# A change to a kernel

A Trainium2 kernel in raw Bass. Each change is traced through the code before it is run; then its result is given, and at the end why.

## The inputs

From the reference program:

~~~python
D_MODEL = 1024
BATCH = 1
SEQ = 256
DEPTH = 2
N_MEM = 256
EPS = 1e-6
NEG_INF = -1e30
MOBA_HEADS = 8
MOBA_HEAD_DIM = 64
MOBA_WIDTH = MOBA_HEADS * MOBA_HEAD_DIM
MOBA_BLOCK = 256
MOBA_TOPK = 3
MOBA_Q_CHUNK = 32
ROPE_THETA = 10000.0
SSM_WIDTH = 512
SSM_GROUP = 16
SSM_GROUPS = SSM_WIDTH // SSM_GROUP
SSM_STATE = 64
DT_MIN = 1e-3
DT_MAX = 1e-1
GDN_HEADS = 4
GDN_HEAD_DIM = 128
GDN_WIDTH = GDN_HEADS * GDN_HEAD_DIM
GDN_CONV = 4
GDN_CHUNK = 64
XA_HEADS = 4
XA_HEAD_DIM = 128
XA_WIDTH = XA_HEADS * XA_HEAD_DIM
D_FF = 2816
N_EXPERTS = 8
TOP_K = 2
N_DENSE = (DEPTH + 1) // 2
N_MOE = DEPTH // 2
N_BRANCH = 3
IN_SIZES = (MOBA_WIDTH, MOBA_WIDTH, MOBA_WIDTH,
            SSM_WIDTH,
            GDN_WIDTH, GDN_WIDTH, GDN_WIDTH,
            GDN_HEADS, GDN_HEADS,
            GDN_WIDTH,
            D_MODEL, D_MODEL, D_MODEL)
D_IN = 3 * MOBA_WIDTH + SSM_WIDTH + 4 * GDN_WIDTH + 2 * GDN_HEADS + N_BRANCH * D_MODEL
~~~

The reference program's inputs, by name, type and shape:

~~~text
x: float32 [1, 256, 1024]
mem: float32 [1, 256, 1024]
positions: int32 [1, 256]
norm_mix: float32 [2, 1024]
w_in: float32 [2, 1024, 7176]
ssm_a_re: float32 [2, 32, 64]
ssm_a_im: float32 [2, 32, 64]
ssm_log_dt: float32 [2, 32]
ssm_b_re: float32 [2, 32, 64, 16]
ssm_b_im: float32 [2, 32, 64, 16]
ssm_c_re: float32 [2, 32, 16, 64]
ssm_c_im: float32 [2, 32, 16, 64]
ssm_d: float32 [2, 512]
ssm_w_glu: float32 [2, 512, 2048]
gdn_conv: float32 [2, 4, 1536]
gdn_a_log: float32 [2, 4]
gdn_dt_bias: float32 [2, 4]
gdn_norm: float32 [2, 128]
w_up_moba: float32 [2, 512, 1024]
w_up_gdn: float32 [2, 512, 1024]
w_out: float32 [2, 1024, 1024]
norm_xa: float32 [2, 1024]
norm_mem: float32 [2, 1024]
xa_wq: float32 [2, 1024, 512]
xa_wk: float32 [2, 1024, 512]
xa_wv: float32 [2, 1024, 512]
xa_wo: float32 [2, 512, 1024]
norm_ffn: float32 [2, 1024]
ffn_w_gate: float32 [1, 1024, 2816]
ffn_w_up: float32 [1, 1024, 2816]
ffn_w_down: float32 [1, 2816, 1024]
moe_w_router: float32 [1, 1024, 8]
moe_w_gate: float32 [1, 8, 1024, 2816]
moe_w_up: float32 [1, 8, 1024, 2816]
moe_w_down: float32 [1, 8, 2816, 1024]
norm_final: float32 [1024]
~~~

## The kernel

This version passes the check below. Parts that the changes do not touch are left out, as marked.

~~~python
import math
from contextlib import ExitStack
import concourse.bass as bass
from concourse import mybir
def hybrid_trunk(nc: bass.Bass, x_d, mem_d, positions_d, norm_mix_d, w_in_d, a_re_d, a_im_d, log_dt_d,
                 b_re_d, b_im_d, c_re_d, c_im_d, ssm_d_d, w_glu_d, conv_d, a_log_d, dt_bias_d,
                 gdn_norm_d, w_up_moba_d, w_up_gdn_d, w_out_d, norm_xa_d, norm_mem_d, wq_d, wk_d, wv_d,
                 wo_d, norm_ffn_d, ffn_gate_d, ffn_up_d, ffn_down_d, router_d, moe_gate_d, moe_up_d,
                 moe_down_d, norm_final_d, out_d):
    F32 = mybir.dt.float32
    I32 = mybir.dt.int32
    ALU = mybir.AluOpType
    ACT = mybir.ActivationFunctionType
    AX = mybir.AxisListType
    P = 128
    SEQ, D = x_d.shape[1], x_d.shape[2]
    DEPTH = w_in_d.shape[0]
    NT = SEQ // P
    KD = D // P
    W = w_up_moba_d.shape[1]
    KW = W // P
    EPS = 1e-6
    NEG = -1e30
    MH, MD = 8, 64
    GH, GD, GL = 4, 128, 64
    NCHUNK = SEQ // GL
    XH, XD = 4, 128
# ... lines 28 to 30 left out
    FC = 256
    NCH = D_FF // FC
# ... lines 33 to 40 left out
    NSLOT = 3
# ... lines 42 to 66 left out
    U_U, U_Q, U_CONV = 0, 1, 11
    U_GLU, U_UPM, U_WK, U_WV, U_UPG, U_OUT, U_WQ, U_WO = 14, 16, 17, 18, 19, 20, 22, 23
# ... lines 69 to 90 left out
    with ctx:
# ... lines 92 to 99 left out
        class Region:
            def __init__(self, buf, end):
                self.buf, self.at, self.end = buf, 0, end
            def take(self, *shape):
                n = int(math.prod(shape))
                v = self.buf[:, self.at:self.at + n]
                self.at += n
                assert self.at <= self.end, (self.at, self.end)
                if len(shape) > 1:
                    names = "abcd"[:len(shape)]
                    v = v.rearrange(f"p ({' '.join(names)}) -> p {' '.join(names)}",
                                    **{n_: s for n_, s in zip(names, shape)})
                return v
# ... lines 113 to 115 left out
        hT = sb("hT", [P, KD, SEQ])
# ... lines 117 to 125 left out
        PH = 11776
        phase_at = next_at()
        phase = sb("phase", [P, PH])
# ... lines 129 to 136 left out
        ones = sb("ones", [P, P])
# ... lines 138 to 144 left out
        before = sb("before", [P, P])
# ... lines 146 to 159 left out
        NG = DEPTH * KD
        gain_mix, gain_xa, gain_mem, gain_ffn = (params[:, i * NG:(i + 1) * NG] for i in range(4))
# ... lines 162 to 178 left out
        rstd_diag = gates[:, 1, 2 * D:2 * D + SEQ].rearrange("p (t n) -> p t n", t=NT)
# ... lines 180 to 184 left out
        ang, turns = spare_half(0, 0), spare_half(0, 1)
# ... lines 186 to 214 left out
        o_tok, g_oT = k_tok, kbeg.rearrange("p t h d -> p (t h d)").rearrange("p (k n) -> p k n", k=KW)
# ... lines 216 to 224 left out
        rx = Region(phase, PH)
        xnT = rx.take(KD, SEQ)
        memnT = hT[:, :, :]
# ... lines 228 to 236 stand in the diff
        f_act = [rf.take(FC) for _ in range(NT)]
        rf.take(2 * KD * P + 2 * FC // P * SEQ)
        r_log = rf.take(NT, NE)
        r_max = rf.take(NT, NE)
        r_w = rf.take(NT, 4)
# ... lines 242 to 269 left out
        fx = over("fx", [P, 2, KD, SEQ], phase_at + 4 * op_at)
# ... lines 271 to 278 left out
        HI, LO = 0, 1
        gain_bc = gates[:, :, :].rearrange("p t n -> p (t n)")[:, 5 * D:6 * D]
        B = [ctx.enter_context(nc.psum_tensor(f"bank{i}", [P, 512], F32)) for i in range(8)]
        x_in, mem_in, par_in, tables_in = sem("x_in"), sem("mem_in"), sem("par_in"), sem("tables_in")
        TABLES = 16 * (3 * DEPTH + 2)
        out_done = sem("out_done")
        slot_full = [sem(f"slot_full{s}") for s in range(NSLOT)]
        piece_full = [slot_full[0], slot_full[1], sem("piece_full2"), slot_full[2]]
        split_hi, split_lo, split_used = sem("split_hi"), sem("split_lo"), sem("split_used")
        fx_hi, fx_ready, actT_hi = sem("fx_hi"), sem("fx_ready"), sem("actT_hi")
# ... lines 289 to 292 left out
        norm_sq, norm_ss, norm_h, norm_ps, hT_ready = sem("norm_sq"), sem("norm_ss"), sem("norm_h"), sem("norm_ps"), sem("hT_ready")
        s5_dt, angle_ready, sin_ready, s5_const = sem("s5_dt"), sem("angle_ready"), sem("sin_ready"), sem("s5_const")
        ws_ready, ws_evac = sem("ws_ready"), sem("ws_evac")
# ... lines 296 to 319 left out
        diag_ready, row_rstd_ps = sem("diag_ready"), sem("row_rstd_ps")
        og_ss, og_rs, og_ready, og_ps, og_T = sem("og_ss"), sem("og_rs"), sem("og_ready"), sem("og_ps"), sem("og_T")
        mg_ready, mg_ps, mg_T, wo_ps, wo_used = sem("mg_ready"), sem("mg_ps"), sem("mg_T"), sem("wo_ps"), sem("wo_used")
        memn_ready, xk_ps, xk_sb = sem("memn_ready"), sem("xk_ps"), sem("xk_sb")
# ... lines 324 to 350 left out
        def gu_at(c, i):
            return i if isinstance(c, int) and c == 0 else c * 6 + (i - 2)
        def down_at(c, i):
            return 6 * NCH - 2 + i if isinstance(c, int) and c == NCH - 1 else c * 6 + (8 + i)
        def gu_buf(c, i):
            return i + 2 if isinstance(c, int) and c == 0 else i
# ... lines 357 to 360 left out
        def full_at(l, c, s, e=0):
            return slot_after_chunk(l, e, 0, s) + (c - s) * (48 // NSLOT)
        def fx_before(l):
            return (l + 1) // 2
        def chunks_of_expert(eng, chunk, alone=1):
            for c in range(alone):
                chunk(c, c)
            loops = (NCH - alone) // NSLOT
            with eng.Fori(0, loops) as r:
                for i in range(NSLOT):
                    chunk(r * NSLOT + (alone + i), (alone + i) % NSLOT)
            for c in range(alone + loops * NSLOT, NCH):
                chunk(c, c % NSLOT)
# ... lines 374 to 432 left out
        def _(sp):
            x_v_ = x_d[0].rearrange("(t p) n -> p t n", p=P)
            sp.dma_start(x[:, :, :], x_v_).then_inc(x_in, 16)
            def load(pieces, l, j):
                for src, at, width in pieces:
                    n = src.shape[2]
                    dst = slot(j)[:, 0:4096].rearrange("p (k w) -> p k w", w=width)[:, :, at:at + n]
                    sp.dma_start(dst, src).then_inc(slot_full[j % NSLOT], 16)
            def layer_units(l):
                for j, pieces in enumerate(mixer_units(l)):
                    if j >= NSLOT:
                        sp.wait_ge(*multiplied(l, j - NSLOT))
# ... lines 445 to 447 left out
                    if l == 0 and j == 0:
                        sp.wait_ge(par_in, 16 * 9)
            def dense_chunks(l):
                gate, up, down = (w[l // 2] for w in (ffn_gate_d, ffn_up_d, ffn_down_d))
                gate = gate.rearrange("(k p) (c f) -> c p k f", p=P, f=FC)
                up = up.rearrange("(k p) (c f) -> c p k f", p=P, f=FC)
                down = down.rearrange("(c k p) n -> c p k n", p=P, k=FC // P)
                first = 6 * NCH * experts_before(l)
                def gate_up(c, s):
                    gu = ring[:, s * SLOT:s * SLOT + 4096].rearrange("p (k b f) -> p k b f", b=2, f=FC)
                    sp.dma_start(gu[:, :, 0, :], gate[c]).then_inc(slot_full[s], 16)
                    sp.dma_start(gu[:, :, 1, :], up[c]).then_inc(slot_full[s], 16)
                def down_(c, s):
                    sp.dma_start(ring[:, s * SLOT + 4096:(s + 1) * SLOT].rearrange("p (k n) -> p k n", n=D),
                                 down[c]).then_inc(slot_full[s], 16)
                def step(c, s):
                    i = isinstance(c, int)
                    if i and c + 1 < NSLOT:
                        sp.wait_ge(*multiplied(l, NUNIT - NSLOT + c + 1))
                    elif not i or c + 1 < NCH:
                        sp.wait_ge(split_lo, gu_at(c + 1 - NSLOT, 3) + (first + 1))
                    if not i or c + 1 < NCH:
                        gate_up(c + 1, (s + 1) % NSLOT)
                    if not i or c >= NSLOT:
                        sp.wait_ge(split_lo, down_at(c - NSLOT, 1) + (first + 1))
                    down_(c, s)
                sp.wait_ge(*multiplied(l, NUNIT - NSLOT))
# ... lines 475 to 483 left out
            def expert_pieces(l):
                gate, up, down = (w[l // 2] for w in (moe_gate_d, moe_up_d, moe_down_d))
                gate = gate.rearrange("e (k p) f -> e p k f", p=P)
                up = up.rearrange("e (k p) f -> e p k f", p=P)
                down = down.rearrange("e (k p) n -> e p k n", p=P)
                first = 6 * NCH * experts_before(l)
                def place_for(kind, n, c):
                    i = piece_at[kind, n, c]
                    if i >= NPIECE:
                        sp.wait_ge(split_lo, first + piece_end[i - NPIECE])
                    else:
                        sp.wait_ge(*multiplied(l, (U_OUT + 1, U_WQ, U_WQ, U_WO)[i]))
# ... lines 496 to 501 left out
                def one_pass(p):
                    for e in range(NE):
# ... lines 504 to 516 left out
                        sp.dma_start(both[:, :, 1, :], up[e][:, :, NFULL * FW:D_FF]).then_inc(piece_full[s], 16)
# ... lines 518 to 530 left out
        def _(pool):
# ... lines 532 to 539 left out
            link(nc.gpsimd.memset(ident[:, :], 0.0))
            nc.gpsimd.affine_select(out=ident[:, :], in_=ident[:, :], pattern=[[-1, P]], base=0,
# ... lines 542 to 556 stand in the diff
            for j in range(MD // 2):
                nc.gpsimd.memset(inv_freq[:, j:j + 1], THETA ** (-2.0 * j / MD))
# ... lines 559 to 563 left out
            pool.wait_ge(par_in, 16 * 9)
            pool.wait_ge(consts, 2)
            nc.gpsimd.tensor_copy(rows[96:128, 1, :].rearrange("p (g s) -> p g s", g=2),
                                  dtr[96:128, :].unsqueeze(2).to_broadcast([32, 2, 64])).then_inc(consts, 1)
# ... lines 568 to 592 left out
            def angle_table(l, q):
# ... lines 594 to 603 left out
                link(nc.gpsimd.tensor_tensor(ang, ang, s_half, ALU.subtract))
                link(nc.gpsimd.tensor_scalar(s_half, turns, C2, None, ALU.mult))
                link(nc.gpsimd.tensor_tensor(ang, ang, s_half, ALU.subtract))
                nc.gpsimd.tensor_scalar(ang, ang, PI_IN, -PI_IN, ALU.min, ALU.max).then_inc(tab_ang, 1)
            for l in range(DEPTH):
# ... lines 609 to 615 stand in the diff
                for c, w in enumerate((c_re_d, c_im_d)):
                    for h in range(2):
# ... lines 618 to 665 left out
        def _(act):
            chain = [0]
            def link(ins):
# ... lines 669 to 675 stand in the diff
            load_ab(0)
# ... lines 677 to 695 left out
            def evac_norm(n, dst, gain, at, done):
                for b in range(4):
                    act.wait_ge(norm_ps, 4 * n + b + 1)
                    for i in range(2):
                        k = 2 * b + i
                        if gain is None:
                            last = nc.scalar.activation(dst[:, k, :], B[4 + b][:, i * SEQ:(i + 1) * SEQ], ACT.Copy)
# ... lines 703 to 709 stand in the diff
                nc.scalar.activation(split[buf][:, HI, :], raw_group(s, i), ACT.Copy).then_inc(split_hi, 1)
            def piece_hi(kind, n, c, i):
# ... lines 712 to 718 left out
                nc.scalar.activation(split_e[j % NBUF][:, HI, :], ring[:, s * PIECE + i * HGRP:s * PIECE + (i + 1) * HGRP],
                                     ACT.Copy).then_inc(split_hi, 1)
            act.wait_ge(par_ps, 1)
# ... lines 722 to 727 stand in the diff
            halve_rstd(0)
# ... lines 729 to 736 left out
            act.wait_ge(mem_in, 16)
# ... lines 738 to 763 left out
            for l in range(DEPTH):
# ... lines 765 to 828 left out
                for s in range(MH + 2):
                    if s < MH:
                        moba_exp(s)
                        nc.scalar.activation(memnT[:, s, :], memT[:, s, :], ACT.Copy,
                                             scale=gain_mem[:, l * KD + s:l * KD + s + 1]).then_inc(memn_ready, 1)
# ... lines 834 to 839 left out
                def keys_copy(b):
                    act.wait_ge(xk_ps, 6 * l + b + 1)
                    nc.scalar.activation(xkT[:, 2 * b:2 * b + 2, :], B[3 if b else 2][:, :].rearrange("p (c n) -> p c n", n=SEQ),
                                         ACT.Copy).then_inc(xk_sb, 1)
                def values_copy(b):
                    act.wait_ge(xk_ps, 6 * l + 2 + b + 1)
# ... lines 846 to 926 left out
                for t in range(NT):
                    act.wait_ge(og_ps, NT * l + t + 1)
                    nc.scalar.activation(g_oT[:, :, t * P:(t + 1) * P], B[4 + t][:, :].rearrange("p (k n) -> p k n", n=P),
                                         ACT.Copy).then_inc(og_T, 1)
# ... lines 931 to 936 left out
                if l % 2 == 1:
                    act.dma_start(gain_bc, norm_ffn_d[l:l + 1, :].to_broadcast([P, D])).then_inc(gain_in, 16)
# ... lines 939 to 942 left out
                for b in range(2):
                    act.wait_ge(xk_ps, 6 * l + 4 + b + 1)
# ... lines 945 to 963 left out
                def xa_oT(h):
                    act.wait_ge(xs_o, XH * l + h + 1)
                    nc.scalar.activation(x_oT[:, h, :], B[6 + h % 2][:, 0:SEQ], ACT.Copy).then_inc(xs_oT, 1)
# ... lines 967 to 976 left out
                if l % 2 == 0:
                    act.wait_ge(slot_full[0], slot_after_chunk(l, 0, 0, 0))
# ... lines 979 to 984 left out
                if l % 2 == 0:
                    for b in range(4):
                        act.wait_ge(norm_ps, 4 * n + b + 1)
                        for i in range(2):
# ... lines 989 to 995 stand in the diff
                else:
                    evac_norm(n, hT[:, :, :], gain_ffn, l * KD, hT_ready)
# ... lines 998 to 1002 left out
                g0 = 6 * NCH * experts_before(l)
                if l % 2 == 0:
                    def tail(c):
                        for t in range(NT):
                            act.wait_ge(act_tr, c * NT + (base + t + 1))
# ... lines 1008 to 1019 stand in the diff
                        act.wait_ge(split_used, gu_at(c, 3) + (g0 + 1))
                        for t in range(NT):
                            if not (head and l == 0):
# ... lines 1023 to 1030 left out
                else:
                    def take_gathered(n):
                        act.wait_ge(he_ps, n + 1)
                        for b in range(2):
                            nc.scalar.activation(fx_e[n % 2][:, HI, 4 * b:4 * b + 4, :],
                                                 B[6 + b][:, :].rearrange("p (k n) -> p k n", n=P),
                                                 ACT.Copy).then_inc(fx_hi, 1)
                    def take_y(n):
                        act.wait_ge(split_used, g0 + group_at["d", n, NFULL, 0] + 1)
# ... lines 1040 to 1050 left out
                    def gate_tanh_(n, c):
                        w = FW if c < NFULL else FC
                        act.wait_ge(split_used, g0 + group_at["g", n, c, 1] + 1)
# ... lines 1054 to 1096 left out
        def _(dve):
# ... lines 1098 to 1109 left out
            def split_rest(at, buf, s, i):
                dve.wait_ge(split_hi, at + 1)
                V.tensor_tensor(split[buf][:, LO, :], raw_group(s, i), split[buf][:, HI, :].bitcast(F32),
                                ALU.subtract).then_inc(split_lo, 1)
            def piece_lo(kind, n, c, i):
                j, s = group_at[kind, n, c, i], piece_at[kind, n, c] % NPIECE
                dve.wait_ge(split_hi, 6 * NCH * experts_before(DEPTH - 1) + j + 1)
                V.tensor_tensor(split_e[j % NBUF][:, LO, :], ring[:, s * PIECE + i * HGRP:s * PIECE + (i + 1) * HGRP],
                                split_e[j % NBUF][:, HI, :].bitcast(F32), ALU.subtract).then_inc(split_lo, 1)
# ... lines 1119 to 1152 left out
            for l in range(DEPTH):
                dve.wait_ge(norm_ss, (1 + 3 * l if l > 0 else 0) + 1)
                for t in range(NT):
                    V.tensor_scalar(rstd_diag[:, t, :], ident[:, :], rstd[:, t:t + 1], None, ALU.mult).then_inc(diag_ready, 1)
                if l == 0:
                    dve.wait_ge(mem_in, 16)
                    dve.wait_ge(norm_ss, 2)
                    for t in range(NT):
                        V.tensor_scalar(mem_tok[:, t, :], mem_tok[:, t, :], mem_rstd[:, t:t + 1], None, ALU.mult).then_inc(norm_h, 1)
                dve.wait_ge(row_rstd_ps, l + 1)
                link(V.tensor_copy(row_rstd, B[3][:, 0:SEQ]))
                row2 = row_rstd.unsqueeze(1).to_broadcast([P, 2, SEQ])
                def ws_scale(w):
                    for b in range(2):
                        dve.wait_ge(ws_ready, 8 * l + 2 * w + b + 1)
                        src = B[(2 if w == 2 else 0) + b][:, :].rearrange("p (c n) -> p c n", n=SEQ)
# ... lines 1169 to 1187 left out
                for f in range(4):
                    c, t = f // 2, f % 2
                    dve.wait_ge(fill_ready, 20 * l + f + 1)
                    src = B[t][:, :].rearrange("p (h c n) -> p h c n", c=2, n=MD // 2)
# ... lines 1192 to 1407 left out
                for k in range(6):
                    for t in range(NT):
# ... lines 1410 to 1414 left out
                        V.tensor_tensor(v, v, B[4 + t][:, :], ALU.subtract).then_inc(xz_ready, 1)
# ... lines 1416 to 1464 left out
                    V.scalar_tensor_tensor(xs, B[i % 2][:, :], 0.5, xs, ALU.mult, ALU.add).then_inc(wo_used, 1)
# ... lines 1466 to 1495 stand in the diff
                    for t in range(NT):
# ... lines 1497 to 1502 left out
                    V.tensor_tensor(r_w[:, :, 0:1], r_max[:, :, 1:2], r_max[:, :, 0:1], ALU.subtract).then_inc(rl_d, 1)
# ... lines 1504 to 1532 left out
                    def row_indices():
                        row, first, kept = comb_row[:, 0], comb_row[:, 1], comb_row[:, 2]
# ... lines 1535 to 1544 left out
                        link(V.scalar_tensor_tensor(first, first, -float((NE - 1) * P), kept, ALU.add, ALU.mult))
                        link(V.tensor_scalar(first, first, float((NE - 1) * P), None, ALU.add))
                        V.tensor_copy(y_at[:, :, :], first)
                        V.tensor_scalar(half_w[:, :, :], r_w[:, :, 2:4].rearrange("p t i -> p i t"), 0.5, None,
                                        ALU.mult).then_inc(rows_used, 1)
# ... lines 1550 to 1563 stand in the diff
                    def tail(c):
                        for t in range(NT):
                            dve.wait_ge(actT_hi, c * NT + (base + t + 1))
                            V.tensor_tensor(f_actT[:, LO, :, t * P:(t + 1) * P],
                                            B[2 + t][:, 0:2 * P].rearrange("p (k n) -> p k n", n=P),
                                            f_actT[:, HI, :, t * P:(t + 1) * P].bitcast(F32),
# ... lines 1570 to 1580 stand in the diff
                            v = c * NT + (base + t + 1)
                            dve.wait_ge(gu_th, v)
                            V.scalar_tensor_tensor(f_a[t], f_th[t], 1.0, B[t][:, 0:FC], ALU.add, ALU.mult).then_inc(gu_a, 1)
                            dve.wait_ge(gu_a, v)
                            if not (head and l == 0):
# ... lines 1586 to 1592 stand in the diff
                    tail(NCH - 1)
                    dve.wait_ge(split_used, 6 * NCH * (experts_before(l) + 1))
# ... lines 1595 to 1599 left out
                else:
# ... lines 1601 to 1630 left out
                    def gathered_lo(n):
                        for b in range(2):
                            dve.wait_ge(fx_hi, 3 * fx_before(l) + 2 * n + b + 1)
# ... lines 1634 to 1636 left out
                        last.then_inc(fx_ready, 1)
                    def tail_lo(n, c):
                        kt = (FW if c < NFULL else FC) // P
                        dve.wait_ge(actT_hi, base + chunk_at(n, c) + 1)
                        V.tensor_tensor(f_actT_e[:, LO, 0:kt, :], B[3][:, 0:kt * P].rearrange("p (k n) -> p k n", n=P),
                                        f_actT_e[:, HI, 0:kt, :].bitcast(F32), ALU.subtract).then_inc(actT_ready, 1)
# ... lines 1643 to 1647 left out
                    def times_up(n, c):
# ... lines 1649 to 1651 left out
                        dve.wait_ge(split_used, g0 + group_at[last_of_up] + 1)
# ... lines 1653 to 1656 left out
                    g0 = 6 * NCH * experts_before(l)
# ... lines 1658 to 1718 left out
        def _(pe):
            mm = nc.tensor.matmul
# ... lines 1721 to 1734 left out
            pe.wait_ge(par_in, 16 * 9)
            rows = phase[:, 0:3 * P].rearrange("p (a n) -> p a n", a=3)
            tr(B[0][:, 0:P], rows[:, 0, :], ident[:, :])
            tr(B[0][:, P:2 * P], rows[:, 1, :], ident[:, :])
            tr(B[0][:, 2 * P:2 * P + 8], rows[0:8, 2, :], ident[0:8, 0:8]).then_inc(par_ps, 1)
            def transpose_memory():
                pe.wait_ge(norm_h, NT)
                for b in range(4):
                    for i in range(2):
                        for t in range(NT):
                            k = 2 * b + i
                            last = tr(B[4 + b][:, i * SEQ + t * P:i * SEQ + (t + 1) * P],
                                      mem_tok[:, t, k * P:(k + 1) * P], ident[:, :])
# ... lines 1748 to 1760 stand in the diff
                        last.then_inc(ready, 1)
            def tokens_out(bank, src, t, w, kt, n0):
                for k in range(kt):
                    last = mm(B[bank][:, :], src[:, k, t * P:(t + 1) * P], w[:, k, n0:n0 + 512],
                              start=k == 0, stop=k == kt - 1)
                return last
            for l in range(DEPTH):
                n = 1 + 3 * l if l > 0 else 0
                if l > 0:
# ... lines 1770 to 1787 stand in the diff
                def turn_b():
# ... lines 1789 to 1800 left out
                def fill(f):
# ... lines 1802 to 1811 left out
                    tokens_out(t, hT[:, :, :], t, w, KD, 0).then_inc(fill_ready, 1)
# ... lines 1813 to 1825 left out
                def s5_out(g):
# ... lines 1827 to 1832 left out
                    for c in range(2):
                        for j in range(2):
                            a = 32 * (2 * (g % 2) + j)
                            last = mm(B[4 + q % 2][a:a + 32, 0:SEQ], cT[:, c, q, a:a + 32], s5_h[g % 2][:, j, c, :],
                                      start=c == 0, stop=c == 1)
                    last.then_inc(y_read, 1)
# ... lines 1839 to 1845 stand in the diff
                fill(3)
# ... lines 1847 to 1884 left out
                def m_out(h):
# ... lines 1886 to 1894 left out
                    mm(o[ps, P:2 * P], vh[:, 1, :], pT[:, 2 * P:3 * P], start=False, stop=True).then_inc(ms_o, 1)
# ... lines 1896 to 1909 left out
                for s in range(MH + 2):
# ... lines 1911 to 1914 left out
                    if 1 <= s <= MH:
# ... lines 1916 to 1925 stand in the diff
                        last.then_inc(up_ps, 1)
                pe.wait_ge(ms_oT, 4 * (l + 1))
                pe.wait_ge(glu_used, 4 * (l + 1))
                up(U_UPM, m_oT, True, 8 * l)
                def memory_keys(half, bank):
# ... lines 1931 to 1936 left out
                    last.then_inc(xk_ps, 1)
                def memory_values(t, ks):
# ... lines 1939 to 1942 left out
                    if k == KD - 1:
                        last.then_inc(xk_ps, 1)
                pe.wait_ge(ms_exp, MH * (l + 1))
                pe.wait_ge(g_step, l + 1)
                mm(B[3][:, 0:NT * GH], cum_mask[:, :], gstep, start=True, stop=True).then_inc(gc_ps, 1)
                pe.wait_ge(memn_ready, KD * (l + 1))
                arrived(l, U_WK)
                memory_keys(0, 2)
                for i in range(4):
                    pe.wait_ge(cv_sq, 4 * l + i + 1)
                    mm(B[4 + i][:, :], ones[:, :], square_tmp[i], start=True, stop=True).then_inc(cv_ss, 1)
# ... lines 1954 to 2051 left out
                for t in range(NT):
                    pe.wait_ge(og_ready, NT * l + t + 1)
                    for h in range(GH):
                        last = tr(B[4 + t][:, h * P:(h + 1) * P], o_tok[:, t, h, :], ident[:, :])
# ... lines 2056 to 2063 stand in the diff
                for b in range(4):
                    for i in range(2):
# ... lines 2066 to 2070 left out
                for n_ in range(2):
                    arrived(l, U_OUT + n_)
                    w = slot(U_OUT + n_)[:, 0:4096].rearrange("p (k w) -> p k w", w=512)
                    for t in range(NT):
                        if n_ == 1:
                            pe.wait_ge(wo_used, 4 * l + t + 1)
                        tokens_out(t, hT[:, :, :], t, w, KD, 0).then_inc(wo_ps, 1)
                        i = 2 * n_ + t
                        if i > 0:
                            pe.wait_ge(wo_used, 4 * l + i)
# ... lines 2081 to 2089 stand in the diff
                    if h >= 2:
                        pe.wait_ge(xs_exp, n - 1)
                    for t in range(NT):
                        last = mm(B[2 + h % 2][:, t * SEQ:(t + 1) * SEQ], xqT[:, h, t * P:(t + 1) * P], xkT[:, h, :],
# ... lines 2094 to 2121 left out
                pe.wait_ge(xs_oT, XH * (l + 1))
                arrived(l, U_WO)
                w = slot(U_WO)[:, 0:4096].rearrange("p (k w) -> p k w", w=D)
                for i in range(4):
                    if i >= 2:
                        pe.wait_ge(xo_used, 4 * l + i - 1)
                    tokens_out(i % 2, x_oT, i % 2, w, KW, (i // 2) * 512).then_inc(xo_ps, 1)
                    if i > 0:
                        pe.wait_ge(xo_used, 4 * l + i)
# ... lines 2131 to 2137 stand in the diff
                    return mm(bank, a[LO], w[HI], start=False, stop=last_one)
                def gate_up_group(at, c, i, src, banks, tiles):
                    pe.wait_ge(split_lo, at + 1)
                    w = split[gu_buf(c, i)].rearrange("p a (k n) -> p a k n", n=512)
                    for bank, (t0, t1) in zip(banks, tiles):
# ... lines 2143 to 2147 left out
                def down_group(at, c, i, src, banks, tiles, first, last_one):
                    pe.wait_ge(split_lo, at + 1)
                    w = split[down_buf(c, i)]
                    for t, (t0, t1) in enumerate(tiles):
                        for n_ in range(2):
                            last = split_product(banks[n_][t][:, :], [src[:, a, i, t0:t1] for a in (HI, LO)],
                                                 [w[:, a, n_ * 512:(n_ + 1) * 512] for a in (HI, LO)],
                                                 first and i == 0, last_one and i == 1)
                    last.then_inc(split_used, 1)
                if l % 2 == 1:
# ... lines 2158 to 2163 stand in the diff
                base = acts_before(l)
                if l % 2 == 0:
# ... lines 2166 to 2170 left out
                    g0 = 6 * NCH * experts_before(l)
# ... lines 2172 to 2179 left out
                    def down(c, first, last_one):
                        pe.wait_ge(actT_ready, at(c, NT - 1))
                        for i in range(2):
                            down_group(g0 + down_at(c, i), NCH - 1 if last_one else 0, i, f_actT, [[B[4], B[5]], [B[6], B[7]]],
                                       tiles, first, last_one)
                    def chunk(c):
                        if not first_of_all(c):
                            pe.wait_ge(act_ready, at(c, NT - 1) - NT)
                        head = isinstance(c, int) and c == 0
# ... lines 2189 to 2198 stand in the diff
                        chunk(r + 2)
                    flip(NCH - 1)
                    down(NCH - 1, False, True)
                else:
# ... lines 2203 to 2208 left out
                    mm(B[1][:, 2 * NE:3 * NE], ones[:, :], chosen[:, 1, cols], start=False, stop=True).then_inc(rl_ps, 1)
                    g0 = 6 * NCH * experts_before(l)
# ... lines 2211 to 2258 left out
                    def input_group(kind, n, c, i, bank):
                        j = group_at[kind, n, c, i]
                        pe.wait_ge(split_lo, g0 + j + 1)
# ... lines 2262 to 2267 left out
                    def output_groups(n, c):
# ... lines 2269 to 2271 left out
                        for i in range(down_groups(c)):
                            j = group_at["d", n, c, i]
                            pe.wait_ge(split_lo, g0 + j + 1)
# ... lines 2275 to 2281 left out
                    def one_pass(p):
# ... lines 2283 to 2286 left out
                        for e in range(NE):
                            n = n0 + e
                            for c in range(NFULL + 1):
                                full, prev = c < NFULL, (chunk_before(n, c) if (e, c) != (0, 0) else None)
# ... lines 2291 to 2297 stand in the diff
                                    flip(*prev)
# ... lines 2299 to 2338 left out
~~~

## The check

Each version is built for the chip and then run in the instruction-level simulator with its race detector on. The run must end, and the outputs must be finite and agree with the reference within bounds. A version can fail by a data race, a semaphore race, a deadlock, NaN or inf, wrong values, a read of memory that it has not written, or a refusal by the build. The simulator fills memory that was never written with NaN and refuses most reads of bytes that still belong to an earlier tile.

## Change 1, to the kernel above

~~~diff
--- before.py
+++ after.py
@@ -228,9 +228,10 @@
         mem_tok = merged
         xkT = gates[:, 0, 0:D].rearrange("p (h n) -> p h n", h=XH)
         x_v = gates[:, 0, D:2 * D].rearrange("p (m n) -> p m n", m=NT)
-        xqT, x_oT = rx.take(XH, SEQ), rx.take(XH, SEQ)
+        xqT = rx.take(XH, SEQ)
         xp = [rx.take(NT, SEQ) for _ in range(2)]
         xpT = [rx.take(NT, SEQ) for _ in range(2)]
+        x_oT = rx.take(XH, SEQ)
         rf = Region(phase, PH)
         f_th = [rf.take(FC) for _ in range(NT)]
         f_a = [rf.take(FC) for _ in range(NT)]
@@ -542,15 +543,7 @@
                                     channel_multiplier=1, compare_op=ALU.not_equal,
                                     fill=1.0).then_inc(consts, 1)
             rows = phase[:, 0:3 * P].rearrange("p (a n) -> p a n", a=3)
-            for i, w in enumerate((norm_mix_d, norm_xa_d, norm_mem_d, norm_ffn_d)):
-                pool.dma_start(rows[i * NG:(i + 1) * NG, 0, :],
-                               w.rearrange("l (k p) -> (l k) p", p=P)).then_inc(par_in, 16)
-            pool.dma_start(rows[64:96, 0, :], a_re_d.rearrange("l (t g) s -> (l t) (g s)", g=2)).then_inc(par_in, 16)
-            pool.dma_start(rows[96:128, 0, :], a_im_d.rearrange("l (t g) s -> (l t) (g s)", g=2)).then_inc(par_in, 16)
-            pool.dma_start(rows[0:96, 1, :], conv_d.rearrange("l i (j p) -> (l i j) p", p=P)).then_inc(par_in, 16)
             dtr = phase[:, 3 * P:3 * P + 2]
-            pool.dma_start(dtr[96:128, :], log_dt_d.rearrange("l (t g) -> (l t) g", g=2)).then_inc(par_in, 16)
-            pool.dma_start(rows[0:8, 2, :], ssm_d_d.rearrange("l (k p) -> (l k) p", p=P)).then_inc(par_in, 16)
             link(nc.gpsimd.memset(ones[:, :], 1.0))
             for i, e in enumerate((EPS, 4.0 * EPS, 1.0)):
                 nc.gpsimd.memset(eps_col[:, i:i + 1], e)
@@ -609,7 +602,7 @@
                 if l > 0:
                     pool.wait_ge(y_added, 4 * ((l + 1) // 2))
                 if l > 0:
-                    pool.wait_ge(hT_ready, 1 + 3 * l)
+                    pool.wait_ge(hT_ready, 4 * (1 + 3 * l))
                 pool.wait_ge(par_ready, 1)
                 pool.dma_start(b_nat[:, 0], b_re_d[l].rearrange("(t g) s n -> (g s) t n", g=2)).then_inc(bc_nat_in, 16)
                 pool.dma_start(b_nat[:, 1], b_im_d[l].rearrange("(t g) s n -> (g s) t n", g=2)).then_inc(bc_nat_in, 16)
@@ -669,7 +662,16 @@
                 chain[0] += 1
                 ins.then_inc(act_chain, 1)
                 act.wait_ge(act_chain, chain[0])
-            act.dma_start(mem_tok, mem_d[0].rearrange("(t p) n -> p t n", p=P)).then_inc(mem_in, 16)
+            rows = phase[:, 0:3 * P].rearrange("p (a n) -> p a n", a=3)
+            dtr = phase[:, 3 * P:3 * P + 2]
+            for i, w in enumerate((norm_mix_d, norm_xa_d, norm_mem_d, norm_ffn_d)):
+                act.dma_start(rows[i * NG:(i + 1) * NG, 0, :],
+                               w.rearrange("l (k p) -> (l k) p", p=P)).then_inc(par_in, 16)
+            act.dma_start(rows[64:96, 0, :], a_re_d.rearrange("l (t g) s -> (l t) (g s)", g=2)).then_inc(par_in, 16)
+            act.dma_start(rows[96:128, 0, :], a_im_d.rearrange("l (t g) s -> (l t) (g s)", g=2)).then_inc(par_in, 16)
+            act.dma_start(rows[0:96, 1, :], conv_d.rearrange("l i (j p) -> (l i j) p", p=P)).then_inc(par_in, 16)
+            act.dma_start(dtr[96:128, :], log_dt_d.rearrange("l (t g) -> (l t) g", g=2)).then_inc(par_in, 16)
+            act.dma_start(rows[0:8, 2, :], ssm_d_d.rearrange("l (k p) -> (l k) p", p=P)).then_inc(par_in, 16)
             def load_ab(l):
                 act.dma_start(ab_w[:, :, :], w_in_d[l].rearrange("(k p) n -> p k n", p=P)
                               [:, :, IN_AB:IN_AB + 2 * GH]).then_inc(ab_in, 16)
@@ -703,7 +705,7 @@
                         else:
                             last = nc.scalar.activation(dst[:, k, :], B[4 + b][:, i * SEQ:(i + 1) * SEQ], ACT.Copy,
                                                         scale=gain[:, at + k:at + k + 1])
-                last.then_inc(done, 1)
+                    last.then_inc(done, 1)
             def split_group(at, buf, s, i):
                 if not (isinstance(at, int) and at < NGRP):
                     act.wait_ge(split_used, at - (NGRP - 1))
@@ -722,6 +724,7 @@
             nc.scalar.activation(params[:, 0:2 * P + 8], B[0][:, 0:2 * P + 8], ACT.Copy).then_inc(par_ready, 1)
             act.wait_ge(par_ready, 1)
             evac_norm(0, hT[:, :, :], gain_mix, 0, hT_ready)
+            act.dma_start(mem_tok, mem_d[0].rearrange("(t p) n -> p t n", p=P)).then_inc(mem_in, 16)
             act.wait_ge(x_in, 16)
             act.wait_ge(consts, 2)
             sum_squares(x[:, :, :], 0)
@@ -989,7 +992,7 @@
                             k = 2 * b + i
                             last = nc.scalar.activation(fx[:, HI, k, :], B[4 + b][:, i * SEQ:(i + 1) * SEQ], ACT.Copy,
                                                         scale=gain_ffn[:, l * KD + k:l * KD + k + 1])
-                        last.then_inc(*((fx_hi, 1) if b < 3 else (hT_ready, 1)))
+                        last.then_inc(*((fx_hi, 1) if b < 3 else (hT_ready, 4)))
                     act.wait_ge(xo_used, 4 * (l + 1))
                     sum_squares(x[:, :, :], n)
                     halve_rstd(n)
@@ -1008,12 +1011,16 @@
                             nc.scalar.activation(f_actT[:, HI, :, t * P:(t + 1) * P],
                                                  B[2 + t][:, 0:2 * P].rearrange("p (k n) -> p k n", n=P),
                                                  ACT.Copy).then_inc(actT_hi, 1)
+                    def gate_up_hi(c, s):
+                        act.wait_ge(slot_full[s], full_at(l, c, s))
+                        for i in range(4):
+                            split_group(gu_at(c, i) + g0, gu_buf(c, i), s, i)
                     def chunk(c, s):
                         head = isinstance(c, int) and c == 0
+                        second = isinstance(c, int) and c == 1
+                        if not second:
+                            gate_up_hi(c + 1 if head else c, (s + 1) % NSLOT if head else s)
                         if not head:
-                            act.wait_ge(slot_full[s], full_at(l, c, s))
-                            for i in range(4):
-                                split_group(gu_at(c, i) + g0, gu_buf(c, i), s, i)
                             tail(c - 1)
                             for i in range(2):
                                 split_group(down_at(c - 1, i) + g0, down_buf(1, i), (s - 1) % NSLOT, 4 + i)
@@ -1466,30 +1473,48 @@
                 dve.wait_ge(norm_ss, 2 + 3 * l + 1)
                 V.tensor_scalar(x_scale, rstd, XD ** -0.5, None, ALU.mult)
                 link(V.tensor_scalar(x_neg, rstd, -XD ** -0.5, None, ALU.mult))
-                for h in range(XH):
+                def xa_max(h):
                     n_, o = XH * l + h, 2 * (h % 2)
                     dve.wait_ge(xs_ps, n_ + 1)
                     if n_ >= 2:
                         dve.wait_ge(xs_exp, n_ - 1)
                     link(V.tensor_reduce(mx[:, o:o + 2], B[2 + h % 2][:, :].rearrange("p (t n) -> p t n", t=NT), AX.X, ALU.max))
                     V.tensor_tensor(nm[:, o:o + 2], mx[:, o:o + 2], x_neg, ALU.mult).then_inc(xs_neg, 1)
+                def xa_norm(h):
+                    n_, o = XH * l + h, 2 * (h % 2)
                     dve.wait_ge(xs_exp, n_ + 1)
                     link(V.reciprocal(rs[:, o:o + 2], rs[:, o:o + 2]))
                     for t in range(NT):
                         last = V.tensor_scalar(xp[h % 2][:, t, :], xp[h % 2][:, t, :], rs[:, o + t:o + t + 1], None, ALU.mult)
                     last.then_inc(xs_norm, 1)
+                xa_max(0)
+                for h in range(XH):
+                    if h + 1 < XH:
+                        xa_max(h + 1)
+                    xa_norm(h)
                 if l % 2 == 0:
                     for i in range(4):
                         split_rest(6 * NCH * experts_before(l) + gu_at(0, i), gu_buf(0, i), 0, i)
                 else:
                     piece_lo("g", 0, 0, 0)
                     piece_lo("g", 0, 0, 1)
-                    piece_lo("u", 0, 0, 0)
+                def ffn_rest(b):
+                    dve.wait_ge(*((fx_hi, 3 * fx_before(l) + b + 1) if b < 3 else (hT_ready, 4 * (4 + 3 * l))))
+                    for i in range(2):
+                        k = 2 * b + i
+                        last = V.scalar_tensor_tensor(fx[:, LO, k, :], B[4 + b][:, i * SEQ:(i + 1) * SEQ],
+                                                      gain_ffn[:, l * KD + k:l * KD + k + 1],
+                                                      fx[:, HI, k, :].bitcast(F32), ALU.mult, ALU.subtract)
+                    last.then_inc(fx_ready, 1)
                 for i in range(4):
                     n_, t = i // 2, i % 2
                     dve.wait_ge(xo_ps, 4 * l + i + 1)
                     xs = x[:, t, n_ * 512:(n_ + 1) * 512]
                     V.tensor_tensor(xs, xs, B[i % 2][:, :], ALU.add).then_inc(xo_used, 1)
+                    if l % 2 == 0 and i >= 2:
+                        ffn_rest(i - 2)
+                if l % 2 == 1:
+                    piece_lo("u", 0, 0, 0)
                 if l % 2 == 1:
                     dve.wait_ge(norm_ss, 3 + 3 * l + 1)
                     dve.wait_ge(rl_ps, l // 2 + 1)
@@ -1550,14 +1575,8 @@
                 base = acts_before(l)
                 if l % 2 == 0:
                     n = 3 + 3 * l
-                    for b in range(4):
-                        dve.wait_ge(*((fx_hi, 3 * fx_before(l) + b + 1) if b < 3 else (hT_ready, n + 1)))
-                        for i in range(2):
-                            k = 2 * b + i
-                            last = V.scalar_tensor_tensor(fx[:, LO, k, :], B[4 + b][:, i * SEQ:(i + 1) * SEQ],
-                                                          gain_ffn[:, l * KD + k:l * KD + k + 1],
-                                                          fx[:, HI, k, :].bitcast(F32), ALU.mult, ALU.subtract)
-                    last.then_inc(fx_ready, 1)
+                    ffn_rest(2)
+                    ffn_rest(3)
                     dve.wait_ge(norm_ss, n + 1)
                     link(V.scalar_tensor_tensor(sq_rstd, rstd, 0.5, rstd, ALU.mult, ALU.mult))
                     g0 = 6 * NCH * experts_before(l)
@@ -1570,11 +1589,16 @@
                                             ALU.subtract).then_inc(actT_ready, 1)
                     def chunk(c, s):
                         head = isinstance(c, int) and c == 0
-                        if not head:
+                        if head:
+                            for i in range(4):
+                                split_rest(gu_at(1, i) + g0, gu_buf(1, i), 1, i)
+                        else:
+                            second = isinstance(c, int) and c == 1
                             for i in range(4):
                                 if i == 3:
                                     tail(c - 1)
-                                split_rest(gu_at(c, i) + g0, gu_buf(c, i), s, i)
+                                if not second:
+                                    split_rest(gu_at(c, i) + g0, gu_buf(c, i), s, i)
                             for i in range(2):
                                 split_rest(down_at(c - 1, i) + g0, down_buf(1, i), (s - 1) % NSLOT, 4 + i)
                         for t in range(NT):
@@ -1586,7 +1610,7 @@
                                 dve.wait_ge(act_tr, c * NT + (base + t + 1 - NT))
                             V.scalar_tensor_tensor(f_act[t], f_a[t], sq_rstd[:, t:t + 1], B[t][:, FC:2 * FC],
                                                    ALU.mult, ALU.mult).then_inc(act_ready, 1)
-                    chunks_of_expert(dve, chunk)
+                    chunks_of_expert(dve, chunk, 2)
                     for i in range(2):
                         c = NCH - 1
                         split_rest(down_at(c, i) + g0, down_buf(c, i), c % NSLOT, 4 + i)
@@ -1748,13 +1772,15 @@
                     last.then_inc(norm_ps, 1)
             def arrived(l, j):
                 pe.wait_ge(slot_full[j % NSLOT], slot_after_unit(l, j))
-            def features_out(l, j, src, banks, ready, free):
+            def features_out(l, j, src, banks, ready, free, norms=None):
                 arrived(l, j)
                 w = slot(j)[:, 0:4096].rearrange("p (k w) -> p k w", w=512)
                 for m in range(4):
                     if m % 2 == 0 and free is not None:
                         free(m // 2)
                     for k in range(KD):
+                        if norms is not None and m == 0 and k % 2 == 0:
+                            pe.wait_ge(hT_ready, norms + k // 2 + 1)
                         last = mm(B[banks[m // 2]][:, (m % 2) * SEQ:(m % 2 + 1) * SEQ],
                                   w[:, k, m * P:(m + 1) * P], src[:, k, :], start=k == 0, stop=k == KD - 1)
                     if m % 2 == 1:
@@ -1770,18 +1796,17 @@
                     for i in range(4):
                         pe.wait_ge(y_added, 4 * (l // 2) + 2 * (i // 2) + 2)
                         transpose_quarter(i)
-                pe.wait_ge(hT_ready, n + 1)
-                features_out(l, U_U, hT[:, :, :], (0, 1), ws_ready, None)
-                for t in range(NT):
-                    pe.wait_ge(diag_ready, NT * l + t + 1)
-                    last = mm(B[3][:, t * P:(t + 1) * P], ones[:, :], rstd_diag[:, t, :], start=True, stop=True)
-                last.then_inc(row_rstd_ps, 1)
+                features_out(l, U_U, hT[:, :, :], (0, 1), ws_ready, None, 4 * n)
                 pe.wait_ge(ab_in, 16 * (l + 1))
                 for t in range(NT):
                     for k in range(KD):
                         last = mm(B[4][:, t * 8:(t + 1) * 8], hT[:, k, t * P:(t + 1) * P], ab_w[:, k, :],
                                   start=k == 0, stop=k == KD - 1)
                 last.then_inc(ab_ps, 1)
+                for t in range(NT):
+                    pe.wait_ge(diag_ready, NT * l + t + 1)
+                    last = mm(B[3][:, t * P:(t + 1) * P], ones[:, :], rstd_diag[:, t, :], start=True, stop=True)
+                last.then_inc(row_rstd_ps, 1)
                 if l == 0:
                     pe.wait_ge(ab_sb, 1)
                     transpose_memory()
@@ -1839,7 +1864,7 @@
                 for f in range(3):
                     fill(f)
                 if l == 0:
-                    pe.wait_ge(hT_ready, 2)
+                    pe.wait_ge(hT_ready, 8)
                 pe.wait_ge(ab_sb, l + 1)
                 turn_b()
                 turn_c()
@@ -1916,10 +1941,10 @@
                         m_tr(s - 1)
                     if s >= 2:
                         m_out(s - 2)
-                def up(j, src, first, n):
+                def up(j, src, first, n, turns=range(4)):
                     arrived(l, j)
                     w = slot(j)[:, 0:4096].rearrange("p (k w) -> p k w", w=D)
-                    for i in range(4):
+                    for i in turns:
                         if i >= 2:
                             pe.wait_ge(up_used, n + i - 1)
                         last = tokens_out(i % 2, src, i % 2, w, KW, (i // 2) * 512)
@@ -2056,8 +2081,8 @@
                     last.then_inc(og_ps, 1)
                     if t == 0:
                         memory_values(1, [6])
-                pe.wait_ge(og_T, NT * (l + 1))
-                up(U_UPG, g_oT, False, 8 * l + 4)
+                    pe.wait_ge(og_T, NT * l + t + 1)
+                    up(U_UPG, g_oT, False, 8 * l + 4, range(1) if t == 0 else range(1, 4))
                 memory_values(1, [7])
                 pe.wait_ge(up_used, 8 * (l + 1))
                 pe.wait_ge(mg_ready, l + 1)
@@ -2081,9 +2106,8 @@
                             transpose_quarter(i - 1)
                 pe.wait_ge(wo_used, 4 * (l + 1))
                 transpose_quarter(3)
-                pe.wait_ge(hT_ready, 3 + 3 * l)
                 pe.wait_ge(xk_sb, 6 * l + 4)
-                features_out(l, U_WQ, xnT, (0, 1), xk_ps, None)
+                features_out(l, U_WQ, xnT, (0, 1), xk_ps, None, 4 * (2 + 3 * l))
                 pe.wait_ge(xk_sb, 6 * l + 6)
                 def x_scores(h):
                     n = XH * l + h
@@ -2131,7 +2155,6 @@
                         transpose_quarter(i - 1)
                 pe.wait_ge(xo_used, 4 * (l + 1))
                 transpose_quarter(3)
-                pe.wait_ge(hT_ready, 4 + 3 * l)
                 def split_product(bank, a, w, first, last_one):
                     mm(bank, a[HI], w[HI], start=first, stop=False)
                     mm(bank, a[HI], w[LO], start=False, stop=False)
@@ -2158,6 +2181,8 @@
                     pe.wait_ge(tables_in, TABLES)
                     for t in range(NT):
                         for k in range(KD):
+                            if t == 0 and k % 2 == 0:
+                                pe.wait_ge(hT_ready, 4 * (3 + 3 * l) + k // 2 + 1)
                             last = mm(B[0][:, t * NE:(t + 1) * NE], hT[:, k, t * P:(t + 1) * P], router_w[:, k, :],
                                       start=k == 0, stop=k == KD - 1)
                     last.then_inc(rl_ps, 1)
@@ -2189,10 +2214,11 @@
                         for i in range(4):
                             if i == 1 and not head:
                                 flip(c - 1)
+                            if head:
+                                pe.wait_ge(fx_ready, 4 * (l // 2) + i + 1)
                             gate_up_group(g0 + gu_at(c, i), c, i, fx, B[0:2], tiles)
                         if not head:
                             down(c - 1, isinstance(c, int) and c == 1, False)
-                    pe.wait_ge(fx_ready, l // 2 + 1)
                     chunk(0)
                     chunk(1)
                     with pe.Fori(0, NCH - 2) as r:
@@ -2291,7 +2317,7 @@
                                 if c == NFULL:
                                     flip(*prev)
                                 if c == 0:
-                                    pe.wait_ge(fx_ready, fx_before(l) + n + 1)
+                                    pe.wait_ge(fx_ready, 4 * fx_before(l) + n + 1)
                                 bank_free(bank_turn(n, c, 0))
                                 input_group("g", n, c, 0, gate_bank(n, c))
                                 if full and prev is not None:
~~~

### Trace

1. The hunks in order.
- `x_oT` moves behind `xp` and `xpT` in region `rx`.
- Nine parameter DMAs leave the Pool queue for ACT; `mem_tok`'s load moves after `evac_norm(0, ...)`.
- `evac_norm` increments `done` per bank, four per norm. The dense FFN norm adds 4 to `hT_ready` at b=3. The hT_ready waits in Pool, PE and DVE are rescaled.
- ACT and DVE split chunk 1's gate/up groups inside chunk 0; DVE runs two chunks alone.
- DVE attention: `xa_max(h + 1)` before `xa_norm(h)`.
- `ffn_rest(b)` gives one `fx_ready` increment per b; two calls move into the output-projection loop. `piece_lo("u", 0, 0, 0)` moves behind that loop.
- PE: `features_out` takes `norms`; the a/b product precedes the diagonal product; `up` takes `turns`; router and dense group waits become finer.

2. hT_ready values. Norm indices are 0 (mix, layer 0), 1 (memory), 2, 3 (layer 0 xa, ffn), 4, 5, 6 (layer 1). Each gives 4: norms 0, 1, 2, 4, 5, 6 through `last.then_inc(done, 1)` inside `for b`, norm 3 through `(hT_ready, 4)`.
- Totals after norms 0 to 6: 4, 8, 12, 16, 20, 24, 28.
- Pool at l=1: `4 * (1 + 3 * l)` = 16, after norm 3.
- PE `4 * n`: layer 0 waits 1..4, layer 1 (n=4) waits 17..20.
- `pe.wait_ge(hT_ready, 8)`: memory norm.
- U_WQ: 9..12, then 21..24. Router: 25..28. DVE b=3 in layer 0: `4 * (4 + 3 * l)` = 16.
All agree. Every printed increment is ACT's, so no wait can be met by another engine's increment. An add of 4 is a plain compute increment; the printed code gives no rule against it beyond the Trainium skill's overview listing steps of 1 for compute, and a hardware add is not tied to that value by any line here. That stays a small doubt.

3. Are the finer waits per bank enough? Bank b carries k = 2b, 2b+1; `features_out` waits `norms + k // 2 + 1` at even k of m=0, so all eight k are ready before m=1. PE writes B[0], B[1] while ACT still reads B[5..7]: separate banks. The a/b product then writes B[4], after the wait for the fourth increment, so ACT has left B[4]. B[0]'s parameter read precedes ACT's `evac_norm` in its strict FIFO queue. The router waits at t=0 only; t=1 follows all four.

4. Does the swapped order of the a/b and diagonal products create a cycle? The a/b product now needs only hT and `ab_in`; the diagonal product needs `diag_ready`, which DVE gives after `norm_ss`. The a/b product lost a dependency and the row product's consumers wait on `row_rstd_ps`. ACT evacuates `ab_ps` independently of row rstd. `transpose_memory` still follows `ab_sb`, so B[4] is clear. No cycle in the printed lines.

5. Parameter DMAs on ACT: nine loads, 4 + 2 + 1 + 1 + 1, so `par_in` reaches 144 = 16*9 as waited. No casts, so the HWDGE queue is allowed by the DMA page of the Trainium skill. `rows` and `dtr` are defined in ACT, and Pool keeps its own for the copy to `rows[96:128, 1, :]`; the conv load touches rows 0:96 only. `mem_in` is issued on ACT before ACT's own `act.wait_ge(mem_in, 16)`, and PE's first transposes, needed by `evac_norm(0)`, do not use memory. That closes.

6. fx_ready. Layer 0 gives 4; PE waits `4 * (l // 2) + i + 1` = 1..4 before groups 0..3. A group holds 1024 columns seen as (k, 512), so two k, the same two as `ffn_rest(i)`. In layer 1 the n-th gathered input gives 5 + n; PE waits `4 * fx_before(l) + n + 1` = 5 + n. `fx_hi` still counts 3 in layer 0, as `3 * fx_before(l)` expects.

7. Could `ffn_rest(0)` at i=2 hang? It needs fx_hi >= 1, so ACT's b=0, so transposes from PE. PE at i=2 issues `tokens_out` (xo_ps 3), waits xo_used >= 2 and does `transpose_quarter(1)`; DVE gave xo_used 3 before calling `ffn_rest(0)`. PE at i=3 waits xo_used >= 2 and >= 3, both given. So quarters 0 and 1, which cover columns 0:512, are done without anything DVE still owes. `ffn_rest(1)` likewise. ACT increments after its second read of the bank, so DVE's read of B[4+b] follows; no bank conflict.

8. Does the early fx LO write hit live data? `x_oT` is still read by PE for i=3. Floats in phase: xnT 0–2048, xqT 2048–3072, xp 3072–4096, xpT 4096–5120, x_oT 5120–6144; formerly x_oT was 3072–4096. The sum stays 6144 of 11776. `op_at` is left out. rf holds 6*256 = 1536 floats before its reserved part; if that is `op_at`, fx HI is 1536–3584 and LO 3584–5632. Then LO k=0..3 is 3584–4608, over xp and xpT, which PE has finished before `xs_oT`; x_oT meets only LO k=6,7, written by `ffn_rest(3)` after hT_ready 16, which follows PE's last projection. Under that reading the move is exactly what the early write requires. The old place would have been hit. Whether other hidden overlays (split buffers) reach 5120–6144 is not printed.

9. Attention on DVE: max0, max1, norm0, max2, norm1, max3, norm2, norm3. Two halves `o = 2 * (h % 2)`: max2 overwrites nm[0:2] after `xs_exp` >= 1, and comes after norm0, so exp(2) cannot overwrite rs before norm0 used it. max(h+1) needs scores(h+1) before norm(h): `x_scores` uses banks 2 + h % 2 and waits only on `xs_exp, n - 1`, for h >= 2. PE's order of scores against transposes is left out; scores one head ahead works, and the two-bank wait suits that.

10. Dense chunks. 11 chunks, alone=2: 0, 1, then 3 trips for 2..10, none left over. ACT in chunk 0 does groups gu_at(1,i) = 4..7 into buffers 0..3, slot 1. If NGRP is 6, groups 6 and 7 wait split_used >= 1 and >= 2, the users of buffers 2 and 3 by chunk 0's groups 0 and 1. PE reaches those after fx_ready 1, 2, already independent of ACT's chunk 0. DVE in chunk 0 does split_lo 5..8, then waits gu_th. In chunk 1: tail(0), then 8, 9 in buffers 4, 5; chunk 2: groups 10..13. Orders on ACT and DVE match. `tail(0)` needs PE's flip(0), issued after group 4, already split.
ACT's `chunks_of_expert` call is left out; `second` needs c to be the integer 1 there, which is not shown. SP reloads slot 1 at split_lo 8, after group 7: right.

11. `up` turns: turn 0 reads g_oT columns 0:128, covered by og_T NT*l+1; turns 1..3 follow og_T 2. Order against `memory_values(1, [6])` and `[7]` is kept. The wait at ACT's og_T copies is only on og_ps. Moving `piece_lo("u")` keeps split_lo's order g, g, u; ACT's side waits for nothing from it.

12. No fault is found in printed lines. The riskiest new access is `ffn_rest(0)` writing fx LO while PE reads `x_oT`, closed by `x_oT = rx.take(XH, SEQ)` after `xpT`, given op_at as in step 8. The remaining risks are hidden: overlays, ACT's alone count, PE's attention order. The forecast is that it passes.

Verdict before the run: it passes the check (chance of passing: 77 in 100).

### Result

The version passed the check.

## Why change 1 passed

A near version failed with a data race:

~~~text
RaceCondition: Single-core race (core 0)
WRITE(fx_51) without proper synchronization with prior op READ(phase) which is PE instruction #1199, but this WRITE is only synchronized with PE instructions through #1194.
Prior Instruction I-9557 :  PE Matmult out=[dt.float32@bank1_set:[[512, 128], [1, 512]]] in=[dt.float32@ring_set+14848:[[18432, 128], [1, 512]], dt.float32@phase_set+3712:[[11776, 128], [1, 128]]] start_tensor_calc=False stop_tensor_calc=False tile_size=(128, 128) tile_position=(0, 0) 
[cut]
~~~

From that version to this one:

~~~diff
--- before.py
+++ after.py
@@ -229,7 +229,8 @@
         xkT = gates[:, 0, 0:D].rearrange("p (h n) -> p h n", h=XH)
         x_v = gates[:, 0, D:2 * D].rearrange("p (m n) -> p m n", m=NT)
-        xqT, x_oT = rx.take(XH, SEQ), rx.take(XH, SEQ)
+        xqT = rx.take(XH, SEQ)
         xp = [rx.take(NT, SEQ) for _ in range(2)]
         xpT = [rx.take(NT, SEQ) for _ in range(2)]
+        x_oT = rx.take(XH, SEQ)
         rf = Region(phase, PH)
         f_th = [rf.take(FC) for _ in range(NT)]
~~~

The riskiest place is `ffn_rest(i - 2)`. Its call at i = 2 writes a quarter of `fx[:, LO]` while PE may still be in the last `tokens_out(i % 2, x_oT, ...)`, and both live in `phase`. Of `ffn_rest(0)`'s waits, `xo_ps` 4 * l + 3 and `fx_hi` both come before PE's i = 3 matmuls end, so only disjoint addresses protect that read.

The near version took `x_oT` straight after `xqT`, at 3072–4096. Its message fits: the read at `phase_set+3712` is 3072 + 2 * 256 + 128, `x_oT` k = 2, second token tile. `ring_set+14848` is slot 2 (12288) + 2 * 1024 + 512, the second column half, into `bank1`: the i = 3 matmul. The write is named only as `fx_51`; likely it is `ffn_rest(0)`'s. With `op_at` at 1536 (left out, consistent with the message), LO k = 0 is 3584–3840, exactly over that read.

`x_oT = rx.take(XH, SEQ)` after `xpT` puts it at 5120–6144. The early writes then cover `xp` and `xpT`, finished before `xs_oT`. Only LO k = 6 and 7 meet `x_oT`, after `hT_ready` reaches 16, which follows PE's last projection.

The rule, from the message: an engine's write needs synchronization with another engine's earlier read of the same bytes.

The trace in hindsight. The forecast was right. Step 8 decided it: it placed `x_oT`, `xp` and `xpT`, and said "The old place would have been hit", which the near version's message bears out. Step 8 took `op_at` as 1536 from the `rf` sum; the message supports it without printing it. Step 4 on ACT's `ab_ps` copy, step 9 on PE's order of scores, step 10 on ACT's chunk count and NGRP, and step 11 on what ACT waits for around `piece_lo("u", 0, 0, 0)` rest on left-out lines; for these inputs in the simulator the pass shows no fault there, without printing those lines. Step 2's doubt about an increment of 4 on `hT_ready` is settled for the simulator only; on a chip it is not run.

To carry over. When a write into an overlaid buffer is moved ahead of a wait that covered the buffer's last reader, compute both address ranges and check that every range the early write covers has already been read for the last time.
